# A change to a kernel

A Trainium2 kernel in Tile. Each change is traced through the code before it is run; then its result is given, and at the end why.

## The inputs

From the reference program:

~~~python
D_MODEL = 1024
BATCH = 1
SEQ = 512
DEPTH = 2
DEC_BATCH = 8
DEC_SEQ = 1
PAST_LEN = 2048
PAGE_SIZE = 128
N_A_LAYERS = DEPTH // 2
N_B_LAYERS = DEPTH - N_A_LAYERS
POOL_WINDOWS = (2, 4, 8, 16)
N_POOL_GROUPS = len(POOL_WINDOWS)
POOL_GROUP = D_MODEL // N_POOL_GROUPS
POOL_BUF = max(POOL_WINDOWS) - 1
HEAD_DIM = 64
N_HEADS = D_MODEL // HEAD_DIM
N_KV_HEADS = 4
GROUP = N_HEADS // N_KV_HEADS
KV_DIM = N_KV_HEADS * HEAD_DIM
WINDOW = 128
BLOCK = WINDOW
ROT_DIM = HEAD_DIM // 4
ROPE_THETA = 500000.0
D_FF = 2816
EPS = 1e-5
kernel_name = 'yoco_pool_swa_sink_macaron_step'
_drawn_inputs = setup_inputs
def setup_inputs(seed: int = 0) -> dict:
    key = jax.random.key(seed)
    ks = jax.random.split(key, 20)
    f32 = jnp.float32
    wb = min(WINDOW, PAST_LEN)
    nrm = lambda k, s, sc: jax.random.normal(k, s, f32) * sc
    return {
        'x_prompt': nrm(ks[0], (BATCH, SEQ, D_MODEL), 1.0),
        'x_sample': nrm(ks[1], (DEC_BATCH, DEC_SEQ, D_MODEL), 1.0),
        'state_pool': nrm(ks[2], (N_A_LAYERS, DEC_BATCH, POOL_BUF, D_MODEL), 1.0),
        'cache_k_win': nrm(ks[3], (DEC_BATCH, wb, N_KV_HEADS, HEAD_DIM), 1.0),
        'cache_v_win': nrm(ks[4], (DEC_BATCH, wb, N_KV_HEADS, HEAD_DIM), 1.0),
        'norm_g': 1.0 + nrm(ks[5], (DEPTH, 3, D_MODEL), 0.05),
        'ffn_w_gate': nrm(ks[6], (DEPTH, 2, D_MODEL, D_FF), D_MODEL ** -0.5),
        'ffn_w_up': nrm(ks[7], (DEPTH, 2, D_MODEL, D_FF), D_MODEL ** -0.5),
        'ffn_w_down': nrm(ks[8], (DEPTH, 2, D_FF, D_MODEL), D_FF ** -0.5),
        'pool_w': nrm(ks[9], (N_A_LAYERS, N_POOL_GROUPS, POOL_GROUP, POOL_GROUP), POOL_GROUP ** -0.5),
        'pool_scale': 1.0 + nrm(ks[10], (N_A_LAYERS, D_MODEL), 0.1),
        'kv_norm_g': 1.0 + nrm(ks[11], (D_MODEL,), 0.05),
        'w_kv': nrm(ks[12], (D_MODEL, 2 * KV_DIM), D_MODEL ** -0.5),
        'w_q': nrm(ks[13], (N_B_LAYERS, D_MODEL, N_HEADS * HEAD_DIM), D_MODEL ** -0.5),
        'w_o': nrm(ks[14], (N_B_LAYERS, N_HEADS * HEAD_DIM, D_MODEL), (N_HEADS * HEAD_DIM) ** -0.5),
        'attn_sinks': nrm(ks[15], (N_B_LAYERS, N_HEADS), 0.5),
        'final_norm_g': 1.0 + nrm(ks[16], (D_MODEL,), 0.05),
    }
def setup_inputs(seed=0):
    import zlib
    import numpy as np
    out = dict(_drawn_inputs(seed))
    spreads = {}
    factors = {'attn_sinks': 8.0}
    for name, (base, spread) in spreads.items():
        noise = np.random.default_rng([zlib.crc32(name.encode()), seed]).standard_normal(out[name].shape)
        drawn = base * np.exp(spread * noise) if base else spread * noise
        out[name] = __import__('jax').numpy.asarray(drawn.astype(out[name].dtype))
    for name, factor in factors.items():
        out[name] = (out[name] * factor).astype(out[name].dtype)
    return out
~~~

## The kernel

This version passes the check below. Parts that the changes do not touch are left out, as marked.

~~~python
import math
from contextlib import ExitStack
import numpy as np
import concourse.bass as bass
import concourse.tile as tile
from concourse import mybir
from concourse.masks import make_identity
from concourse._compat import with_exitstack
F32 = mybir.dt.float32
F32R = mybir.dt.float32r
I32 = mybir.dt.int32
AF = mybir.ActivationFunctionType
ALU = mybir.AluOpType
AX = mybir.AxisListType
P = 128
D = 1024
KT = 8
FF = 2816
SP = 512
NS = 8
TOK = SP + NS
TW = TOK + NS
H = TOK // 2
PARTS = (8, 8, 6)
LAG = 2
VLAG = 3
NH = 3
NPL = (4, 3, 2, 3)
HD = 64
NB = SP // P
WINS = (2, 4, 8, 16)
EPS = 1e-5
PAST = 2048
NEG = -1.0e30
C_MASK = 0
C_COS = C_MASK + 512
C_SIN = C_COS + TOK
C_SEL = C_SIN + TOK
C_AB = C_SEL + 32
C_END = C_AB + 2
B_G = 0
B_S = 512
B_T = 520
B_W = 776
def shape_constants():
    c = np.zeros((P, C_END), np.float32)
    q = np.arange(P)[:, None]
# ... lines 48 to 71 left out
    for gi, w in enumerate(WINS):
# ... lines 73 to 76 left out
        for b in range(NS):
            band[112 + b, gi, B_S + b] = 1.0 / w - 1.0
            band[120 + b, gi, B_S + b] = 1.0 / w
    return c, band
def rows(raw):
    return raw.rearrange("p k c -> p (k c)").rearrange("p (r k c) -> p r k c", r=2, k=KT)
class Weights:
    def __init__(self, nc, rawp, splp, chunks_ahead, ahead):
        self.nc, self.rawp, self.splp = nc, rawp, splp
        self.ca, self.ahead = chunks_ahead, ahead
        self.chunks, self.items = [], []
        self.nl = self.na = self.ns = self.ng = 0
        self.late = None
        self.pin = lambda ins: ins
    def chunk(self, *dmas):
        self.chunks.append([list(dmas), None, None])
        return len(self.chunks) - 1
    def piece(self, ch, view):
        self.items.append([ch, view, None])
    def last(self):
        if self.late is not None:
            self.piece(*self.late)
            self.late = None
    def load(self, i):
        while self.nl <= min(i, len(self.chunks) - 1):
            self.begin(len(self.chunks[self.nl][0]))
            self.nl += 1
    def begin(self, n):
        c = self.chunks[self.nl]
        if c[1] is None:
            c[1] = self.rawp.tile([P, KT, 256], F32, tag="raw", name=f"raw{self.nl}")
        for f in c[0][:n]:
            f(c[1])
        c[0] = c[0][n:]
    def add_up(self, i):
        while self.na <= min(i, len(self.chunks) - 1):
            c = self.chunks[self.na]
            if c[2]:
                c[2](c[1])
            self.na += 1
    def sums(self, ch, again):
        G, V, tmp = self.nc.gpsimd, self.nc.vector, {}
        def blk(raw, r, c):
            return rows(raw)[:, r - 1, 4 * c - 4 : 4 * c, :]
        def loaded(raw):
            s1 = self.splp.tile([P, 4, P], F32, tag="S", name="S", bufs=4)
            tmp[1] = s1
            again(s1)
            G.dma_start(s1, blk(raw, 2, 2), accum_op=ALU.add)
            G.dma_start(blk(raw, 2, 1), blk(raw, 1, 1), accum_op=ALU.add)
        self.chunks[ch][2] = loaded
        def s2(raw):
            V.tensor_tensor(blk(raw, 1, 1), blk(raw, 1, 1), tmp[1], op=ALU.add)
            return blk(raw, 1, 1)
        def s4(raw):
            V.tensor_tensor(blk(raw, 1, 2), blk(raw, 1, 2), blk(raw, 1, 1), op=ALU.add)
            return blk(raw, 1, 2)
        self.piece(ch, lambda raw: blk(raw, 1, 1))
        self.piece(ch, lambda raw: tmp[1])
        self.last()
        self.piece(ch, s2)
        self.piece(ch, lambda raw: blk(raw, 1, 2))
        self.piece(ch, s4)
        self.piece(ch, lambda raw: blk(raw, 2, 1))
        self.late = (ch, lambda raw: blk(raw, 2, 2))
    def _split(self, i):
        nc = self.nc
        while self.ns <= min(i, len(self.items) - 1):
            it = self.items[self.ns]
            self.load(it[0])
            self.add_up(it[0])
            src = it[1](self.chunks[it[0]][1])
            n = src.shape[1]
            wh = self.splp.tile([P, 4, P], F32R, tag="wh", name="wh")
            wl = self.splp.tile([P, 4, P], F32R, tag="wl", name="wl")
            dh, dl = wh[:, :n, :], wl[:, :n, :]
            if len(src.shape) == 4:
                dh = dh.rearrange("p k (e d) -> p k e d", e=2)
                dl = dl.rearrange("p k (e d) -> p k e d", e=2)
            self.pin(nc.scalar.activation(dh, src, AF.Copy))
            self.pin(nc.vector.tensor_tensor(dl, src, dh.bitcast(F32), op=ALU.subtract))
            it[2] = (wh, wl)
            held = any(c < it[0] for c, _, _ in self.items[self.ns + 1 : self.ns + 3])
            self.load(it[0] + self.ca - held)
            self.add_up(it[0] + 1)
            self.ns += 1
    def get(self):
        self._split(self.ng)
        w = self.items[self.ng][2]
        self.ng += 1
        return w
    def prefetch(self):
        self._split(self.ng - 1 + self.ahead)
@with_exitstack
def yoco_step(ctx, tc, ins, outs):
    nc = tc.nc
    (x_prompt, x_sample, state_pool, cache_k, cache_v, norm_g, w_gate, w_up, w_down, pool_w, pool_scale,
     kv_norm_g, w_kv, w_q, w_o, attn_sinks, final_norm_g, consts, bands) = ins
    y_prompt, y_sample, pool_prompt, pool_sample, k_win_p, v_win_p, k_win_s, v_win_s = outs
    V, S, T = nc.vector, nc.scalar, nc.tensor
    cp = ctx.enter_context(tc.tile_pool(name="cp", bufs=1))
    big = ctx.enter_context(tc.tile_pool(name="big", bufs=8))
    rawp = ctx.enter_context(tc.tile_pool(name="rawp", bufs=3))
    splp = ctx.enter_context(tc.tile_pool(name="splp", bufs=6))
    psp = ctx.enter_context(tc.tile_pool(name="psp", bufs=4, space=bass.MemoryType.PSUM))
    cnt = [0]
    def duo():
        cnt[0] += 1
        return psp.tile([P, 2, 512], F32, tag="ps", name=f"ps{cnt[0]}")
    def ps():
        return duo()[:, 0, :]
    def pair(tags, shape, dtype=F32R):
        return tuple(big.tile(shape, dtype, tag=t, name=t) for t in tags)
    XX, TT, HH = ("xh", "xl"), ("th", "tl"), ("hh", "hl")
    def split(dst, src, scale=None):
        hi, lo = dst
        if scale is None:
            S.activation(hi, src, AF.Copy)
            V.tensor_tensor(lo, src, hi.bitcast(F32), op=ALU.subtract)
        else:
            S.activation(hi, src, AF.Copy, scale=scale)
            V.scalar_tensor_tensor(lo, src, scale, hi.bitcast(F32), op0=ALU.mult, op1=ALU.subtract)
    def later(ins):
        return tc.keep_in_program_order(ins)
    W = Weights(nc, rawp, splp, 2, 5)
    def ld(dst, src):
        return lambda raw: later(nc.sync.dma_start(dst(raw), src))
    def plain(ch, kt, col):
        n = (kt + 1) // 2
        for k0, k1 in ((0, n), (n, kt)):
            W.piece(ch, lambda raw, k0=k0, k1=k1: raw[:, k0:k1, col : col + P])
            W.last()
    def plan_ffn(l, f):
        g3 = w_gate[l, f].rearrange("(k p) c -> p k c", p=P)
        u3 = w_up[l, f].rearrange("(k p) c -> p k c", p=P)
        d3 = w_down[l, f].rearrange("(k p) c -> p k c", p=P)
        t0 = 0
        for n in PARTS:
            for j in range(t0, t0 + n):
                c = slice(j * P, (j + 1) * P)
                cuts = ((0, 4), (4, 8)) if (l, f, j) == (0, 0, 0) else ((0, 8),)
                ch = W.chunk(
                    *[
                        ld(lambda raw, k=k, o=o: rows(raw)[:, o, k[0] : k[1], :], w3[:, k[0] : k[1], c])
                        for k in cuts
                        for o, w3 in ((0, g3), (1, u3))
                    ]
                )
                if j < NPL[2 * l + f]:
                    for k0 in (0, 4):
                        for o in (0, 1):
                            W.piece(ch, lambda raw, k0=k0, o=o: rows(raw)[:, o, k0 : k0 + 4, :])
                else:
                    W.sums(ch, ld(lambda t: t, u3[:, :4, c]))
            for c in range(4):
                ch = W.chunk(ld(lambda raw, n=n: raw[:, :n, :], d3[:, t0 : t0 + n, c * 256 : (c + 1) * 256]))
                plain(ch, n, 0)
                plain(ch, n, P)
            t0 += n
    plan_ffn(0, 0)
    plan_ffn(0, 1)
    kv3 = w_kv.rearrange("(k p) c -> p k c", p=P)
    for c in range(2):
        ch = W.chunk(ld(lambda raw: raw, kv3[:, :, c * 256 : (c + 1) * 256]))
        for k0 in (0, 4):
            for col in (0, P):
                W.piece(ch, lambda raw, k0=k0, col=col: raw[:, k0 : k0 + 4, col : col + P])
    plan_ffn(1, 0)
    wq5 = w_q[0].rearrange("(k p) (g e i d) -> p k g e i d", p=P, g=2, e=2, i=4)
    for t in range(0, 8, 2):
        gp, i = t // 4, t % 4
        ch = W.chunk(
            *[
                ld(
                    lambda raw, e=e: raw.rearrange("p k (e i d) -> p k e i d", e=2, i=2)[:, :, e],
                    wq5[:, :, gp, e, i : i + 2, :],
# ... lines 253 to 256 left out
        for j in range(2):
            for k0 in (0, 4):
                W.piece(
                    ch,
                    lambda raw, j=j, k0=k0: raw.rearrange("p k (e i d) -> p k e i d", e=2, i=2)[:, k0 : k0 + 4, :, j, :],
                )
    wo5 = w_o[0].rearrange("(g e i d) c -> e d g i c", g=2, e=2, i=4)
    for g in range(2):
        for c in range(2):
            half = lambda raw: raw.rearrange("p k c -> p (k c)").rearrange("p (k c) -> p k c", k=4)
            ch = W.chunk(
                *[
                    ld(
                        lambda raw, e=e: half(raw)[e * 64 : (e + 1) * 64],
                        wo5[e, :, g, :, c * 512 : (c + 1) * 512],
# ... lines 272 to 275 left out
            for m in range(4):
                W.piece(ch, lambda raw, m=m: half(raw)[:, :, m * P : (m + 1) * P])
    plan_ffn(1, 1)
    ident = cp.tile([P, P], F32, name="ident")
    make_identity(nc, ident)
    ones = cp.tile([P, P], F32, name="ones")
    V.memset(ones, 1.0)
    acc = cp.tile([P, TW], F32, name="acc")
    V.memset(acc[:, TOK:], 0.0)
    x = [cp.tile([P, TOK], F32, name=f"x{k}") for k in range(KT)]
    gT = cp.tile([P, 72], F32, name="gT")
    def gcol(n, k):
        return gT[:, n * 8 + k : n * 8 + k + 1]
    N_KV, N_FIN, N_PS = 6, 7, 8
    r_tok = cp.tile([P, 8], F32, name="r_tok")
    R = cp.tile([P, TOK], F32, name="R")
    def hcols(t, hf):
        return t[:, hf * H : (hf + 1) * H]
    def halves(t):
        return t.rearrange("p (h c) -> p h c", h=2)
    def square(k, pool, tag, order=lambda ins: ins):
        sq = pool.tile([P, TOK], F32, tag=tag, name="sq", bufs=1 if tag == "rp0" else 2)
        S.activation(sq, x[k], AF.Square)
        if k == 0:
            order(V.tensor_copy(acc[:, :TOK], sq))
        else:
            order(V.tensor_tensor(acc[:, :TOK], acc[:, :TOK], sq, op=ALU.add))
    pss_ = [None]
    nsb = [4]
    def rstd_tok(t0=0, t1=5):
        pss_[0] = duo()
        pss = pss_[0][:, 0, :]
        for t in range(t0, t1):
            lo = t * P if t < 4 else 400
            T.matmul(pss[:, t : t + 1], acc[:, lo : lo + P], ones[:, 0:1], start=True, stop=True)
        v, y, t_ = (cp.tile([P, 5], F32, tag=n, name=n)[:, t0:t1] for n in ("nv", "ny", "nt"))
# ... lines 312 to 314 left out
        for it in range(3):
            V.tensor_tensor(t_, y, y, op=ALU.mult)
            V.scalar_tensor_tensor(t_, t_, -0.5, v, op0=ALU.mult, op1=ALU.mult)
            o = r_tok[:, t0:t1] if it == 2 else y
            V.scalar_tensor_tensor(o, t_, 1.5, y, op0=ALU.add, op1=ALU.mult)
    def rstd_samples():
        pr2 = pss_[0][:, 0, 8 : 8 + NS]
        T.matmul(pr2, r_tok[:, 4:5].broadcast_to([P, P]), ident[:, 112:120], start=True, stop=True)
        S.copy(R[:, SP:], pr2)
    def rstd_all():
        pr, pr2 = pss_[0][:, 1, :], pss_[0][:, 0, 8 : 8 + NS]
        for t in range(4):
            T.matmul(
                pr[:, t * P : (t + 1) * P], r_tok[:, t : t + 1].broadcast_to([P, P]), ident, start=True, stop=True
            )
        T.matmul(pr2, r_tok[:, 4:5].broadcast_to([P, P]), ident[:, 112:120], start=True, stop=True)
        S.copy(R[:, :SP], pr)
        S.copy(R[:, SP:], pr2)
    def terms(w, xx):
        return ((w[0], xx[0]), (w[0], xx[1]), (w[1], xx[0]))
    def mm(w, kk, mov, banks, first, last, halves=(0, 1), pin=lambda ins: ins):
        for i, (a, b) in enumerate(terms(w, mov)):
            for hf in halves:
                ins = T.matmul(
                    banks[:, hf, :H],
                    a[:, kk, :],
                    hcols(b, hf),
                    start=(first and i == 0),
                    stop=(last and i == 2),
                )
                pin(ins)
    def mm_tile(mov, banks, prefetch=True):
        nk = len(mov)
        n = (nk + 1) // 2
        for k0, k1 in ((0, n), (n, nk)):
            w = W.get()
            if prefetch:
                W.prefetch()
            for k in range(k0, k1):
                mm(w, k - k0, mov[k], banks, k == 0, k == nk - 1)
    def product(mov, bank, more=False):
        w = W.get()
        W.prefetch()
        for kk in range(4):
            for i, (a, b) in enumerate(terms(w, mov[kk])):
                T.matmul(
                    bank[:, :H],
                    a[:, kk, :],
                    b,
                    start=(not more and kk == 0 and i == 0),
                    stop=(kk == 3 and i == 2),
                    skip_group_check=more,
                )
    def hidden(g, hs):
        hp = pair(hs.tags, [P, TOK])
        split(hp, g)
        hs.append(hp)
    class Hidden(list):
        def __init__(self, tags):
            self.tags = tags
    copied, there = [], [False]
    def known():
        there[0] = True
        while copied:
            copied.pop(0)()
    def plain_tile(tmp, mov, hs, hooks):
        pg, pu = duo(), duo()
        for k0 in (0, 4):
            for banks in (pg, pu):
                w = W.get()
                W.prefetch()
                for k in range(k0, k0 + 4):
                    mm(w, k - k0, mov[k], banks, k == 0, k == KT - 1)
                if hooks:
                    hooks.pop(0)()
        plain_end(tmp, pg, pu, hs)
    def plain_end(tmp, pg, pu, hs):
        g = tmp.tile([P, TOK], F32, tag="g", name="g")
        t = tmp.tile([P, TOK], F32, tag="t", name="t")
        if not there[0]:
            S.copy(halves(g), pg[:, :, :H])
            S.copy(halves(t), pu[:, :, :H])
            def rest():
                V.tensor_tensor(g, g, R, op=ALU.mult)
                S.activation(g, g, AF.Silu)
                V.scalar_tensor_tensor(g, t, -1.0, g, op0=ALU.mult, op1=ALU.mult)
                hidden(g, hs)
            copied.append(rest)
        else:
            V.tensor_tensor(halves(g), pg[:, :, :H], halves(R), op=ALU.mult)
            S.activation(t, g, AF.Silu)
# ... lines 406 to 408 left out
    def finish():
        if unfinished:
            unfinished.pop()()
    def strassen_tile(tmp, xx, tt, hs):
        B = lambda src, ks, hf: [tuple(hcols(z, hf) for z in src[k]) for k in ks]
        lo, up = range(4), range(4, 8)
        g = tmp.tile([P, TOK], F32, tag="g", name="g")
        t = tmp.tile([P, TOK], F32, tag="t", name="t")
        sa = tmp.tile([P, TOK], F32, tag="sa", name="sa")
        sb = tmp.tile([P, H], F32, tag="sb", name="sb", bufs=nsb[0])
# ... lines 419 to 433 left out
        def rest():
            V.tensor_tensor(hcols(g, 1), sb, hcols(t, 1), op=ALU.mult)
            product(B(tt, up, 1), a, True)
            V.tensor_tensor(hcols(g, 0), a[:, :H], hcols(t, 0), op=ALU.mult)
            hidden(g, hs)
        unfinished.append(rest)
    def sums(tmp, n, tt):
        for k in range(4):
            xa = tmp.tile([P, TOK], F32, tag="sa", name="xa")
            xb = tmp.tile([P, TOK], F32, tag="sa", name="xb")
            for kk, xn in ((k, xa), (k + 4, xb)):
                S.activation(xn, x[kk], AF.Copy, scale=gcol(n, kk))
            t12 = tmp.tile([P, TOK], F32, tag="sb", name="t12", bufs=nsb[0])
            t34 = tmp.tile([P, TOK], F32, tag="sb", name="t34", bufs=nsb[0])
            b11, b12, b21, b22 = hcols(xa, 0), hcols(xa, 1), hcols(xb, 0), hcols(xb, 1)
            t1, t2, t3, t4 = hcols(t12, 0), hcols(t12, 1), hcols(t34, 0), hcols(t34, 1)
            later(V.tensor_tensor(t1, b11, b12, op=ALU.subtract))
            V.scalar_tensor_tensor(t2, t1, -1.0, b22, op0=ALU.mult, op1=ALU.subtract)
            tt[k] = pair(TT, [P, TOK])
            split(tt[k], t12)
            yield
            later(V.tensor_tensor(t3, b22, b12, op=ALU.subtract))
            V.scalar_tensor_tensor(t4, t2, -1.0, b21, op0=ALU.mult, op1=ALU.subtract)
            tt[k + 4] = pair(TT, [P, TOK])
            split(tt[k + 4], t34)
            yield
    def ffn(fi, tmp, mov, hooks, tt, tags, after, before_last=None, first=None, by_halves=None):
        j = 0
        for pi, n in enumerate(PARTS):
            last = pi == len(PARTS) - 1
            hs = Hidden(tags)
            for _ in range(n):
                if j == 0 and first is not None:
                    plain_end(tmp, *first, hs)
                elif j < NPL[fi]:
                    plain_tile(tmp, mov, hs, hooks)
                else:
                    while hooks:
                        hooks.pop(0)()
                    strassen_tile(tmp, mov, tt, hs)
                j += 1
            nk = (n + 1) // 2
            rest = NH if last and by_halves is not None else 0
            def add(m, bank, hfs):
                c = slice(hfs[0] * H, (hfs[-1] + 1) * H)
                u = tmp.tile([P, TOK], F32, tag="sb", name="u", bufs=nsb[0])[:, c]
                parts = lambda z: z.rearrange("p (h c) -> p h c", c=H)
                V.tensor_tensor(parts(u), bank[:, hfs[0] : hfs[-1] + 1, :H], parts(R[:, c]), op=ALU.mult)
                V.scalar_tensor_tensor(x[m][:, c], u, -0.5, x[m][:, c], op0=ALU.mult, op1=ALU.add)
            banks = {m: duo() for m in (0, 1)}
            late = []
            for m in (0, 1):
                for k0, k1 in ((0, nk), (nk, n)):
                    w = W.get()
                    for k in range(k0, min(k1, n - 1)):
                        mm(w, k - k0, hs[k], banks[m], k == 0, False)
                    finish()
                late.append((w, m))
            for w, m in late:
                mm(w, n - 1 - nk, hs[n - 1], banks[m], False, True)
            W.prefetch()
            for m in range(KT - rest):
                if m > 1:
                    banks[m] = duo()
                    mm_tile(hs, banks[m])
                add(m, banks[m], (0, 1))
                if last:
                    if before_last is not None:
                        next(before_last, None)
                    after(m)
            ws = {}
            for hf in range(2 if rest else 0):
                for m in range(KT - rest, KT):
                    if not hf:
                        banks[m] = duo()
                        ws[m] = W.get(), W.get()
                    for k in range(n):
                        mm(ws[m][k // nk], k % nk, hs[k], banks[m], k == 0, k == n - 1, (hf,))
                    add(m, banks[m], (hf,))
                    by_halves(m, hf)
    def ff_pool():
        return tc.tile_pool(name="ff", bufs=2)
    def deferred(n, tmp, tag, tags, lst, w=TOK):
        def f(k):
            z = pair(tags, [P, w])
            split(tuple(a[:, :TOK] for a in z), x[k], gcol(n, k))
            lst.append(z)
            square(k, tmp, tag)
        return f
    def start_hooks(tmp, n, tt, late):
        steps = sums(tmp, n, tt)
        step = lambda: next(steps, None)
        there[0] = False
        none = lambda: None
        def norm():
            rstd_tok()
            step()
        def norm_all():
            rstd_all()
            known()
        return [none] * late + [norm, none, norm_all] + [step] * 7
    mov1 = []
    with ff_pool() as tmp:
        xv = x_prompt[0].rearrange("(b p) c -> p b c", p=P)
        xt = {}
        def load_x(eng, c, b2):
            xt[c, b2] = big.tile([P, 2, 256], F32, tag=TT[b2], name="xt")
            later(eng.dma_start(xt[c, b2], xv[:, 2 * b2 : 2 * b2 + 2, c * 256 : (c + 1) * 256]))
        grow = tmp.tile([48, P], F32, tag="g", name="grow")
        grow2 = tmp.tile([24, P], F32, tag="g", name="grow2")
        later(nc.scalar.dma_start(grow, norm_g.rearrange("l n (k p) -> (l n k) p", p=P)))
        xs = [big.tile([NS, 512], F32, tag=t, name="xs") for t in HH]
        for i in range(2):
            later(nc.scalar.dma_start(xs[i], x_sample[:, 0, i * 512 : (i + 1) * 512]))
        for b2 in range(2):
            load_x(nc.sync, 0, b2)
        W.begin(2)
        warm = cp.tile([P, 1], F32, name="warm")
        later(S.activation(warm, ones[:, 0:1], AF.Square))
        for b2 in range(2):
            load_x(nc.scalar, 1, b2)
        for b2 in range(2):
            load_x(nc.sync, 2, b2)
        W.load(0)
        for b2 in range(2):
            load_x(nc.sync, 3, b2)
        W.load(2)
        nc.gpsimd.dma_start(grow2[0:8, :], kv_norm_g.rearrange("(k p) -> k p", p=P))
        nc.gpsimd.dma_start(grow2[8:16, :], final_norm_g.rearrange("(k p) -> k p", p=P))
        nc.gpsimd.dma_start(grow2[16:24, :], pool_scale.rearrange("l (k p) -> (l k) p", p=P))
        sinks = cp.tile([P, 64], F32, name="sinks")
        nsinks = cp.tile([P, 64], F32, name="nsinks")
        sink_s = cp.tile([P, 2], F32, name="sink_s")
        sraw = cp.tile([P, 16], F32, name="sraw")
        mov0, tt = [], {}
        pd = duo()
        for i in range(7):
            later(T.matmul(pd[:, 1, :P], ones, ones, start=True, stop=True))
        later(T.transpose(pd[:, 0, :48], grow, ident[:48, :48]))
        later(S.copy(gT[:, :48], pd[:, 0, :48]))
        def x_tile(k):
            pd = duo()
            for b in range(NB):
                src = xt[k // 2, b // 2][:, b % 2, (k % 2) * P : (k % 2 + 1) * P]
                later(T.transpose(pd[:, 0, b * P : (b + 1) * P], src, ident))
            src = xs[k // 4][:, (k % 4) * P : (k % 4 + 1) * P]
            later(T.transpose(pd[:, 1, :NS], src, ident[:NS, :NS]))
            px = pd.rearrange("p b c -> p (b c)")[:, :TOK]
            xh, xl = pair(XX, [P, TOK])
            later(S.activation(xh, px, AF.Copy, scale=gcol(0, k)))
            later(V.scalar_tensor_tensor(xl, px, gcol(0, k), xh.bitcast(F32), op0=ALU.mult, op1=ALU.subtract))
            mov0.append((xh, xl))
            def copy():
                if k % 2:
                    later(S.copy(x[k], px))
                else:
                    later(V.tensor_copy(x[k], px))
            return copy
        W.pin = later
        first = duo(), duo()
        copies = [x_tile(0)]
        ws = [W.get()]
        copies.append(x_tile(1))
        ws.append(W.get())
        for k in range(KT):
            if k == 3:
                ws = [ws[0], ws[1], W.get(), W.get()]
            for o, banks in enumerate(first):
                mm(ws[k // 4 * 2 + o], k % 4, mov0[k], banks, k == 0, k == KT - 1, pin=later)
                if not o:
                    copies.pop(0)()
                    if k + 2 < KT:
                        copies.append(x_tile(k + 2))
            if k > 4:
                W.prefetch()
        W.pin = lambda ins: ins
        for k in range(KT):
            square(k, tmp, "g")
        pd = duo()
        T.transpose(pd[:, 0, 48:72], grow2, ident[:24, :24])
        S.copy(gT[:, 48:], pd[:, 0, 48:72])
        prep = {}
        sel = cp.tile([P, 34], F32, name="sel")
        sts = cp.tile([P, KT, NS], F32, name="sts")
        def pool_prep():
            wp3 = pool_w[0].rearrange("g (k p) c -> p (g k) c", p=P)
            def raw(shape, src):
                r = splp.tile(shape, F32, tag="S", name="pr", bufs=4)
                nc.scalar.dma_start(r, src)
                return r
            st = [raw([120, 512], state_pool[0, :, :, i * 512 : (i + 1) * 512].rearrange("b r c -> (b r) c")) for i in (0, 1)]
            nc.scalar.dma_start(sel, consts[:, C_SEL : C_SEL + 34])
            pst = ps()
# ... lines 627 to 637 left out
            for i in range(4):
                raws.append(raw([P, 2, 256], wp3[:, 2 * i : 2 * i + 2, :]))
            for i in range(4):
                prep["w", i] = pair(TT, [P, 2, 256])
                split(prep["w", i], raws[i])
                raws.append(raw([P, 512], bands[:, i, :512]))
                yield
            for i in range(4):
                G = big.tile([P, B_T], F32R, tag="th", name="G")
                S.activation(G[:, :512], raws[4 + i], AF.Copy)
                prep["G", i] = G
                raws.append(raw([P, B_W - 512], bands[:, i, 512:]))
            yield
            for i in range(4):
                S.activation(prep["G", i][:, 512:], raws[8 + i][:, : B_T - 512], AF.Copy)
                bt = big.tile([P, 2, 256], F32R, tag="tl", name="bt")
# ... lines 654 to 657 left out
        after = deferred(1, tmp, "g", XX, mov1, TW)
        ffn(0, tmp, mov0, start_hooks(tmp, 0, tt, 2), tt, HH, after, pool_prep(), first)
    with tc.tile_pool(name="pm", bufs=2) as pm:
        for k in range(KT):
            split(tuple(z[:, TOK:TW] for z in mov1[k]), sts[:, k, :])
        tok0 = (0, 128, 256, 384, 400)
        r5 = pm.tile([P, 1], F32, name="r5", bufs=1)
        def zt(gi):
            pd = duo()
            banks = [pd[:, 0, :], pd[:, 1, :], ps()]
            wh, wl = prep["w", gi]
            views = []
            for tau in range(5):
                o = banks[tau // 2][:, (tau % 2) * 256 : (tau % 2) * 256 + 256]
                views.append(o)
                n = 0
                for kk in range(2):
                    xh, xl = mov1[2 * gi + kk]
                    s = slice(tok0[tau], tok0[tau] + P)
                    for a, b in ((xh, wh), (xh, wl), (xl, wh)):
                        T.matmul(o, a[:, s], b[:, kk, :], start=(n == 0), stop=(n == 5))
                        n += 1
            return views
        def zt_evac(views):
            zh = pm.tile([P, 5, 256], F32R, tag="zh", name="zh")
            zl = pm.tile([P, 5, 256], F32R, tag="zl", name="zl")
            for tau in range(5):
                split((zh[:, tau, :], zl[:, tau, :]), views[tau], r_tok[:, tau : tau + 1] if tau < 4 else r5)
            return zh, zl
        def band(gi, zz):
            zh, zl = zz
            Gt, (th, tl) = prep["G", gi], (prep["T", gi][:, 0, :], prep["T", gi][:, 1, :])
            G = lambda c: Gt[:, B_G + c : B_G + c + 256]
            for mi in range(2):
# ... lines 692 to 697 left out
                for half, lst in ((0, pl), (1, pr)):
                    for i, (tau, z, b) in enumerate(lst):
                        T.matmul(
# ... lines 701 to 703 left out
                            start=(i == 0),
                            stop=(i == len(lst) - 1),
                        )
                bs = Gt[:, B_S : B_S + NS]
# ... lines 708 to 716 left out
                split(z, x[m], gcol(2, m))
                mov2.append(z)
        mov2 = []
        hx = pm.tile([P, KT, P], F32, name="hx", bufs=1)
# ... lines 721 to 738 left out
        for a in range(2):
# ... lines 740 to 742 left out
            hrow = splp.tile([120, 512], F32, tag="S", name="hrow", bufs=4)
# ... lines 744 to 748 left out
    with ff_pool() as tmp:
        later(nc.sync.dma_start(pool_sample[0, :, 0:14, :], state_pool[0, :, 1:15, :]))
        for dst, src in ((k_win_s, cache_k), (v_win_s, cache_v)):
            later(
                nc.sync.dma_start(
                    dst[:, 0:127].rearrange("b s g d -> b s (g d)"), src[:, 1:128].rearrange("b s g d -> b s (g d)")
                )
            )
        later(nc.sync.dma_start(sraw, attn_sinks.broadcast_to([P, 16])))
        for b in range(NS):
            later(nc.sync.dma_start(sink_s[b * 16 : (b + 1) * 16, 0:1], attn_sinks.rearrange("l h -> h l")))
        tt = {}
        ffn(1, tmp, mov2, start_hooks(tmp, 2, tt, 2), tt, HH, deferred(N_KV, tmp, "g", XX, movk))
    kvs = ExitStack()
    kvp = kvs.enter_context(tc.tile_pool(name="kvp", bufs=1))
    kT = [kvp.tile([P, TOK], F32, tag="kT", name=f"kT{g}", bufs=2) for g in range(2)]
    vtok = kvp.tile([P, NB, 256], F32, name="vtok")
    knew = kvp.tile([NS, 256], F32, name="knew")
    vnew = kvp.tile([NS, 256], F32, name="vnew")
    swap = [i + 8 if i < 8 else i - 8 if i < 16 else i for i in range(32)]
    def rope(out, banks, cosr, sinr, pool, tags):
        n = 1 if tags[0] == "rp0" else 2
        raw = pool.tile([P, TOK], F32, tag=tags[0], name="rp0", bufs=n)
        sw = pool.tile([P, TOK], F32, tag=tags[1], name="rp1", bufs=n)
        S.copy(halves(raw), banks[:, :, :H])
        V.tensor_tensor(out, raw, cosr, op=ALU.mult)
        V.stream_shuffle(sw, raw, swap)
        V.tensor_tensor(sw, sw, sinr, op=ALU.mult)
        V.tensor_tensor(out, out, sw, op=ALU.add)
    mov4 = []
    nsb[0] = 3
    with ff_pool() as tmp:
# ... lines 781 to 787 left out
        cs = rawp.tile([P, 2, TOK], F32, tag="raw", name="cs")
        nc.scalar.dma_start(cs.rearrange("p a t -> p (a t)"), consts[:, C_COS : C_COS + 2 * TOK])
        def kv_pass(after):
            banks = [duo() for _ in range(2)]
            for k0 in (0, 4):
                ws = [W.get(), W.get()]
                W.prefetch()
                for k in range(k0, k0 + 4):
                    for w, bk in zip(ws, banks):
                        mm(w, k - k0, movk[k], bk, k == 0, k == KT - 1)
                    after(k)
            return banks
        def during_k(k):
            if k == 1:
                rstd_tok()
            if k == 3:
                rstd_all()
        mov3, tt = [], {}
        steps = sums(tmp, 3, tt)
        def during_v(k):
            mov3.append(pair(HH, [P, TOK]))
            split(mov3[k], x[k], gcol(3, k))
            if k >= 4:
                next(steps)
# ... lines 812 to 817 left out
        vT = [tmp.tile([P, TOK], F32, tag="g", name="vT") for g in range(2)]
        for g in range(2):
            V.tensor_tensor(halves(vT[g]), vb[g][:, :, :H], halves(R), op=ALU.mult)
        def outputs():
            win = tmp.tile([P, 256], F32, tag="t", name="win")
# ... lines 823 to 829 left out
            nc.gpsimd.dma_start(k_win_s[:, 127].rearrange("b g d -> b (g d)"), knew)
            for b2 in range(2):
                pv = ps()
                for b in (2 * b2, 2 * b2 + 1):
                    for g in range(2):
                        o = (b % 2) * 256 + g * P
                        T.transpose(pv[:, o : o + P], vT[g][:, b * P : (b + 1) * P], ident)
                S.copy(vtok[:, 2 * b2 : 2 * b2 + 2, :], pv.rearrange("p (b c) -> p b c", b=2))
            nc.gpsimd.dma_start(v_win_p[0].rearrange("s g d -> s (g d)"), vtok[:, 3, :])
            pvs = ps()
# ... lines 840 to 844 left out
        def attention_prep():
            for i in range(4):
                kc.append(splp.tile([P, 2, 256], F32, tag="S", name="kc", bufs=4))
                later(nc.sync.dma_start(kc[i], cache_k[2 * i : 2 * i + 2].rearrange("b s g d -> s b (g d)")))
                nc.gpsimd.dma_start(kc[i][0:1], knew[2 * i : 2 * i + 2, :])
            yield
            for i in range(4):
                z = pair(("tl", "tl"), [P, SP])
                if i < 2:
                    kk.append(z)
                    split(z, kT[i][:, :SP])
                else:
                    vv.append(tuple(a.rearrange("p (b c) -> p b c", b=2) for a in z))
                    split(vv[-1], vtok[:, 2 * i - 4 : 2 * i - 2, :])
                if i:
# ... lines 860 to 867 left out
        hooks = [step, outputs] + [step] * 4
        ffn(2, tmp, mov3, hooks, tt, XX, deferred(4, tmp, "g", HH, mov4), attention_prep())
    nsb[0] = 4
    mov5, mov6 = [], []
    with tc.tile_pool(name="at", bufs=2) as at:
        cst = at.tile([P, 512], F32, name="cst", bufs=1)
        nc.scalar.dma_start(cst, consts[:, C_MASK : C_MASK + 512])
        csq = rawp.tile([P, 2, TOK], F32, tag="raw", name="csq")
        nc.scalar.dma_start(csq.rearrange("p a t -> p (a t)"), consts[:, C_COS : C_COS + 2 * TOK])
        cosq, sinq = csq[:, 0, :], csq[:, 1, :]
        qz = [at.tile([P, 2, 4, NS], F32, name=f"qz{g}", bufs=1) for g in range(2)]
        for g in range(2):
            nc.gpsimd.memset(qz[g], 0.0)
        r8 = at.tile([P, NB], F32, name="r8", bufs=1)
        nr8 = at.tile([P, NB, 2], F32, name="nr8", bufs=1)
        oS = at.tile([P, KT, NS], F32, name="oS", bufs=1)
        oT = [big.tile([P, SP], F32, tag="th", name="oT") for t in range(KT)]
        def q_half(banks, k0):
            w = W.get()
            W.prefetch()
            for k in range(k0, k0 + 4):
                mm(w, k - k0, mov4[k], banks, k == 0, k == KT - 1)
        def q_evac(t, banks):
            qT = at.tile([P, TOK], F32, tag="qT", name="qT", bufs=1)
            rope(qT, banks, cosq, sinq, at, ("rp0", "rp1"))
            qq = pair(XX, [P, SP])
            split(qq, qT[:, :SP])
            for e in range(2):
                rows = slice(e * 64, e * 64 + 64)
                V.tensor_copy(qz[t // 4][rows, e, t % 4, :], qT[rows, SP:])
            return qq
        class Unit:
            def __init__(self, t, h):
                self.t, self.h = t, h
                self.bs = (2 * h, 2 * h + 1)
# ... lines 903 to 917 left out
            def softmax(self):
                c0 = self.t * 8 + self.h * 4
                mx, nm, es, den = (at.tile([P, 4], F32, tag=n, name=n) for n in ("mx", "nm", "es", "den"))
                self.sms = []
                for bi, b in enumerate(self.bs):
                    if (2 * self.t + self.h) % 3 < 2:
                        sm = at.tile([P, 512], F32, tag="sm", name="sm", bufs=4)
                    else:
                        sm = kvp.tile([P, TOK], F32, tag="kT", name="sm", bufs=2)
# ... lines 927 to 1008 left out
        def q_part(t, h):
            if h == 0:
                qb[t] = duo()
            q_half(qb[t], 4 * h)
# ... lines 1013 to 1022 left out
        rs8 = at.tile([P, NS], F32, name="rs8", bufs=1)
# ... lines 1024 to 1030 left out
        prT = at.tile([P, P], F32, name="prT", bufs=1)
        sT = at.tile([P, P], F32, name="sT", bufs=1)
# ... lines 1033 to 1046 left out
        def sample_softmax():
            pd = ps()
            T.transpose(pd[:, :P], sT, ident)
            smx = at.tile([P, 4], F32, name="smx", bufs=1)
            pr = at.tile([P, P], F32, name="pr", bufs=1)
# ... lines 1052 to 1059 left out
        def sample_turn(pr):
            pk = ps()
            T.transpose(pk[:, :P], pr, ident)
            V.tensor_copy(prT, pk[:, :P])
# ... lines 1064 to 1080 left out
        def o_split():
            t = len(mov5)
            z = pair(HH, [P, TOK])
            split(tuple(a[:, :SP] for a in z), oT[t])
            mov5.append(z)
        def o_samples(t):
            split(tuple(a[:, SP:TOK] for a in mov5[t]), oS[:, t, :])
        parts = {}
        def o_part(m, k0, halves_=(0, 1), after=None):
            if m not in parts:
                parts[m] = duo(), W.get()
                W.prefetch()
            bank, w = parts[m]
            for k in range(k0, k0 + 4):
                mm(w, k - k0, mov5[k], bank, k == k0, k == k0 + 3, halves_)
            if halves_[-1] == 1:
                V.tensor_tensor(halves(x[m]), bank[:, :, :H], halves(x[m]), op=ALU.add)
                del parts[m]
                if after is not None:
                    after(m)
        pr_s, vc = [], []
        def load_values():
            vc.append(rawp.tile([P, NS, 256], F32, tag="raw", name="vc"))
            later(nc.sync.dma_start(vc[0], cache_v.rearrange("b s g d -> s b (g d)")))
            nc.gpsimd.dma_start(vc[0][0:1], vnew)
# ... lines 1106 to 1149 left out
    with ff_pool() as tmp:
        tt = {}
        yt = [tmp.tile([P, 4, 512], F32, name="yt", bufs=1)]
        ys = []
        xgs, waiting = {}, []
        def turn(k, t0=0, t1=5):
# ... lines 1156 to 1161 left out
            if k == 4 and len(yt) < 2:
                yt.append(rawp.tile([P, 4, 512], F32, tag="raw", name="yt1"))
            if t1 > 4 and k % 4 == 0:
                ys.append(big.tile([P, 512], F32, tag=XX[k // 4], name="ys"))
# ... lines 1166 to 1172 left out
        def scaled(k, c):
            if k not in xgs:
                xgs[k] = tmp.tile([P, TOK], F32, tag=("t", "sa")[k % 2], name="xg")
            S.activation(xgs[k][:, c], x[k][:, c], AF.Copy, scale=gcol(N_FIN, k))
        def final_after(k):
            square(k, tmp, "g")
            scaled(k, slice(0, TOK))
            waiting.append(k)
            if len(waiting) > 2:
                turn(waiting.pop(0))
        def store(tiles):
# ... lines 1184 to 1197 left out
        def final_half(k, hf):
            c = slice(hf * H, (hf + 1) * H)
            sq = tmp.tile([P, TOK], F32, tag="g", name="sq")
            S.activation(sq[:, c], x[k][:, c], AF.Square)
            V.tensor_tensor(acc[:, c], acc[:, c], sq[:, c], op=ALU.add)
            scaled(k, c)
            if not hf and waiting:
                turn(waiting.pop(0))
            if (k, hf) > (KT - NH, 0) and not hf:
# ... lines 1207 to 1214 left out
        ffn(3, tmp, mov6, start_hooks(tmp, 5, tt, 1), tt, HH, final_after, by_halves=final_half)
# ... lines 1216 to 1218 left out
_INS = ['x_prompt', 'x_sample', 'state_pool', 'cache_k_win', 'cache_v_win', 'norm_g', 'ffn_w_gate', 'ffn_w_up',
        'ffn_w_down', 'pool_w', 'pool_scale', 'kv_norm_g', 'w_kv', 'w_q', 'w_o', 'attn_sinks', 'final_norm_g']
_OUTS = [((1, 512, 1024), 'float32'), ((8, 1, 1024), 'float32'), ((1, 1, 15, 1024), 'float32'),
         ((1, 8, 15, 1024), 'float32'), ((1, 128, 4, 64), 'float32'), ((1, 128, 4, 64), 'float32'),
         ((8, 128, 4, 64), 'float32'), ((8, 128, 4, 64), 'float32')]
def kernel(**inputs):
# ... lines 1225 to 1232 left out
    for name, a in given.items():
        arrays[f"in_{name}_dram"] = a
        args.append(nc.dram_tensor(f"in_{name}_dram", a.shape, mybir.dt.from_np(a.dtype), kind="ExternalInput").ap())
    outs = []
    for i, (shape, dtype) in enumerate(_OUTS):
        dt = mybir.dt.from_np(np.dtype(dtype))
        outs.append(nc.dram_tensor(f"out_{i}_dram", shape, dt, kind="ExternalOutput").ap())
# ... lines 1240 to 1244 left out
~~~

## The check

Each version is built for the chip and then run in the instruction-level simulator with its race detector on. The run must end, and the outputs must be finite and agree with the reference within bounds. A version can fail by a data race, a semaphore race, a deadlock, NaN or inf, wrong values, a read of memory that it has not written, or a refusal by the build. The simulator fills memory that was never written with NaN and refuses most reads of bytes that still belong to an earlier tile. Tile gives a tile its slot at its first write; tiles of one tag take their slots in the order in which the code first writes them, while other ready work may be reordered; a deadlock over slots is found when the kernel is built.

## Change 1, to the kernel above

~~~diff
--- before.py
+++ after.py
@@ -26,6 +26,7 @@
 VLAG = 3
 NH = 3
 NPL = (4, 3, 2, 3)
+FIRST = ((0, 2), (2, 4), (4, 8))
 HD = 64
 NB = SP // P
 WINS = (2, 4, 8, 16)
@@ -139,7 +140,7 @@
         self.piece(ch, s4)
         self.piece(ch, lambda raw: blk(raw, 2, 1))
         self.late = (ch, lambda raw: blk(raw, 2, 2))
-    def _split(self, i):
+    def ready(self, i):
         nc = self.nc
         while self.ns <= min(i, len(self.items) - 1):
             it = self.items[self.ns]
@@ -161,12 +162,12 @@
             self.add_up(it[0] + 1)
             self.ns += 1
     def get(self):
-        self._split(self.ng)
+        self.ready(self.ng)
         w = self.items[self.ng][2]
         self.ng += 1
         return w
     def prefetch(self):
-        self._split(self.ng - 1 + self.ahead)
+        self.ready(self.ng - 1 + self.ahead)
 @with_exitstack
 def yoco_step(ctx, tc, ins, outs):
     nc = tc.nc
@@ -199,8 +200,8 @@
     def later(ins):
         return tc.keep_in_program_order(ins)
     W = Weights(nc, rawp, splp, 2, 5)
-    def ld(dst, src):
-        return lambda raw: later(nc.sync.dma_start(dst(raw), src))
+    def ld(dst, src, eng=nc.sync):
+        return lambda raw: later(eng.dma_start(dst(raw), src))
     def plain(ch, kt, col):
         n = (kt + 1) // 2
         for k0, k1 in ((0, n), (n, kt)):
@@ -214,18 +215,22 @@
         for n in PARTS:
             for j in range(t0, t0 + n):
                 c = slice(j * P, (j + 1) * P)
-                cuts = ((0, 4), (4, 8)) if (l, f, j) == (0, 0, 0) else ((0, 8),)
+                cuts = FIRST if (l, f, j) == (0, 0, 0) else ((0, 8),)
                 ch = W.chunk(
                     *[
-                        ld(lambda raw, k=k, o=o: rows(raw)[:, o, k[0] : k[1], :], w3[:, k[0] : k[1], c])
+                        ld(
+                            lambda raw, k=k, o=o: rows(raw)[:, o, k[0] : k[1], :],
+                            w3[:, k[0] : k[1], c],
+                            nc.scalar if len(cuts) > 1 and o == 0 and k[1] <= 4 else nc.sync,
+                        )
                         for k in cuts
                         for o, w3 in ((0, g3), (1, u3))
                     ]
                 )
                 if j < NPL[2 * l + f]:
-                    for k0 in (0, 4):
+                    for k0, k1 in cuts if len(cuts) > 1 else ((0, 4), (4, 8)):
                         for o in (0, 1):
-                            W.piece(ch, lambda raw, k0=k0, o=o: rows(raw)[:, o, k0 : k0 + 4, :])
+                            W.piece(ch, lambda raw, k0=k0, k1=k1, o=o: rows(raw)[:, o, k0:k1, :])
                 else:
                     W.sums(ch, ld(lambda t: t, u3[:, :4, c]))
             for c in range(4):
@@ -536,27 +541,30 @@
     with ff_pool() as tmp:
         xv = x_prompt[0].rearrange("(b p) c -> p b c", p=P)
         xt = {}
-        def load_x(eng, c, b2):
+        def load_x(c, b2):
             xt[c, b2] = big.tile([P, 2, 256], F32, tag=TT[b2], name="xt")
-            later(eng.dma_start(xt[c, b2], xv[:, 2 * b2 : 2 * b2 + 2, c * 256 : (c + 1) * 256]))
+            later(nc.sync.dma_start(xt[c, b2], xv[:, 2 * b2 : 2 * b2 + 2, c * 256 : (c + 1) * 256]))
+        def load_x1(k):
+            xt[0, k] = big.tile([P, NB, P], F32, tag=TT[k], name="xt")
+            later(nc.sync.dma_start(xt[0, k], xv[:, :, k * P : (k + 1) * P]))
         grow = tmp.tile([48, P], F32, tag="g", name="grow")
         grow2 = tmp.tile([24, P], F32, tag="g", name="grow2")
+        xs = [big.tile([NS, 512], F32, tag=t, name="xs") for t in HH]
+        warm = cp.tile([P, 1], F32, name="warm")
+        load_x1(0)
         later(nc.scalar.dma_start(grow, norm_g.rearrange("l n (k p) -> (l n k) p", p=P)))
-        xs = [big.tile([NS, 512], F32, tag=t, name="xs") for t in HH]
-        for i in range(2):
-            later(nc.scalar.dma_start(xs[i], x_sample[:, 0, i * 512 : (i + 1) * 512]))
-        for b2 in range(2):
-            load_x(nc.sync, 0, b2)
         W.begin(2)
-        warm = cp.tile([P, 1], F32, name="warm")
+        later(nc.scalar.dma_start(xs[0], x_sample[:, 0, :512]))
+        load_x1(1)
+        W.begin(2)
+        later(nc.scalar.dma_start(xs[1], x_sample[:, 0, 512:]))
         later(S.activation(warm, ones[:, 0:1], AF.Square))
         for b2 in range(2):
-            load_x(nc.scalar, 1, b2)
-        for b2 in range(2):
-            load_x(nc.sync, 2, b2)
+            load_x(1, b2)
         W.load(0)
-        for b2 in range(2):
-            load_x(nc.sync, 3, b2)
+        for c in (2, 3):
+            for b2 in range(2):
+                load_x(c, b2)
         W.load(2)
         nc.gpsimd.dma_start(grow2[0:8, :], kv_norm_g.rearrange("(k p) -> k p", p=P))
         nc.gpsimd.dma_start(grow2[8:16, :], final_norm_g.rearrange("(k p) -> k p", p=P))
@@ -567,14 +575,17 @@
         sraw = cp.tile([P, 16], F32, name="sraw")
         mov0, tt = [], {}
         pd = duo()
-        for i in range(7):
+        for i in range(9):
             later(T.matmul(pd[:, 1, :P], ones, ones, start=True, stop=True))
         later(T.transpose(pd[:, 0, :48], grow, ident[:48, :48]))
         later(S.copy(gT[:, :48], pd[:, 0, :48]))
         def x_tile(k):
             pd = duo()
             for b in range(NB):
-                src = xt[k // 2, b // 2][:, b % 2, (k % 2) * P : (k % 2 + 1) * P]
+                if k < 2:
+                    src = xt[0, k][:, b, :]
+                else:
+                    src = xt[k // 2, b // 2][:, b % 2, (k % 2) * P : (k % 2 + 1) * P]
                 later(T.transpose(pd[:, 0, b * P : (b + 1) * P], src, ident))
             src = xs[k // 4][:, (k % 4) * P : (k % 4 + 1) * P]
             later(T.transpose(pd[:, 1, :NS], src, ident[:NS, :NS]))
@@ -591,21 +602,29 @@
             return copy
         W.pin = later
         first = duo(), duo()
+        ws = {}
+        def weights(i):
+            k0, k1 = FIRST[i]
+            two = [(W.get(), k0) for o in range(2)]
+            for k in range(k0, k1):
+                ws[k] = two
+        ws_g = (W.get(), 0)
         copies = [x_tile(0)]
-        ws = [W.get()]
+        ws[0] = ws[1] = [ws_g, (W.get(), 0)]
         copies.append(x_tile(1))
-        ws.append(W.get())
         for k in range(KT):
-            if k == 3:
-                ws = [ws[0], ws[1], W.get(), W.get()]
+            if k in (1, 3):
+                weights((k + 1) // 2)
             for o, banks in enumerate(first):
-                mm(ws[k // 4 * 2 + o], k % 4, mov0[k], banks, k == 0, k == KT - 1, pin=later)
+                w, k0 = ws[k][o]
+                mm(w, k - k0, mov0[k], banks, k == 0, k == KT - 1, pin=later)
                 if not o:
                     copies.pop(0)()
                     if k + 2 < KT:
                         copies.append(x_tile(k + 2))
-            if k > 4:
-                W.prefetch()
+            if k == 5:
+                W.ready(W.ng + 3)
+        W.prefetch()
         W.pin = lambda ins: ins
         for k in range(KT):
             square(k, tmp, "g")
~~~

### Trace

1. The diff, in order.
   - `FIRST`: three cuts of the first gate/up chunk.
   - `_split` becomes `ready`; `get` and `prefetch` call it.
   - `ld` gains `eng`.
   - `plan_ffn`: chunk 0 has 6 DMAs and 6 pieces instead of 4 and 4 (tags `raw`, `wh`, `wl`), with two DMAs on the scalar queue.
   - `load_x1`: two tiles `[P, NB, P]` on tags `th` and `tl`; DMA order changes and `W.begin(2)` runs twice.
   - Warm-up matmuls go from 7 to 9 in `pd[:, 1, :P]`.
   - `x_tile` picks its source by `k < 2`.
   - The opening loop uses a dict `ws`, `weights(i)`, one `W.ready(W.ng + 3)` at k=5, and one `W.prefetch()` after the loop.

2. Rename. `_split` had two callers, in `get` and `prefetch`, and both are changed. The new outside call uses `W.ready`, and no printed line still names `_split`.

3. Chunk 0's DMA list. The order is g(0,2), u(0,2), g(2,4), u(2,4), g(4,8), u(4,8). The engine expression and `w3[...]` are arguments, evaluated when `ld` is called, while `k` and `o` are lambda defaults, so no late binding can swap them. `nc.scalar` gets g(0,2) and g(2,4), and the other four go to sync. Scalar and sync both issue HWDGE transfers, and these are plain fp32 copies with no cast, which the Trainium skill allows there.

4. Is all of chunk 0 written? First `W.begin(2)`: `c[1] is None`, so raw0 is made, two DMAs run and four remain. Second: two more run into the same tile and two remain. `W.load(0)`: `nl` is 0, `begin(len(...))` runs the last two, and `nl` becomes 1. `W.load(2)` then issues chunks 1 and 2. Every k-tile of both halves of raw0 gets exactly one write. The two queues write disjoint slices, and the splits that read them are traced afterwards, so Tile's dependencies carry the completion waits.

5. Pieces of width 2. For items 0 to 3, `src` is `[P, 2, 128]`, so n=2 and `dh` and `dl` are the first two of four blocks in `wh` and `wl`. Blocks 2 and 3 are never written. Does any matmul read them? `ws[0]` and `ws[1]` carry k0=0, giving kk 0 and 1. `weights(1)` runs at k=1, since (1+1)//2=1, and sets `ws[2]` and `ws[3]` with k0=2: kk 0 and 1. `weights(2)` runs at k=3 and sets `ws[4..7]` with k0=4: kk 0 to 3 of items 4 and 5, which are full width. No unwritten block is read.

6. Gate and up order. Items alternate g, u. `ws_g` is item 0 and the next `get` is item 1, so `ws[0]` is [g, u]. `weights` fetches o=0 then o=1 from the same alternation. `first[0]` takes gate and `first[1]` takes up, as `plain_end(tmp, *first, hs)` expects. Starts are at k=0 and stops at k=7, once per bank; splitting the weights adds no second start.

7. Slots of `wh` and `wl` (6 each). Items 0 to 5 fill all six. At k=5, `ng` is 6, so `ready(9)` splits items 6 to 9 into the slots of items 0 to 3. Their last readers are k=1 for items 0, 1 and k=3 for items 2, 3, all traced earlier. After the loop `prefetch` is `ready(6-1+5)=ready(10)`; item 10 needs item 4's slot, whose last reader is k=7, also traced earlier. No pinned split waits on a matmul that comes after it in the program.

8. Slots of `raw` (3). Item 0 calls `load(2)`, already done. Item 6 is chunk 1's first piece and calls `load(3)`, which takes raw0's slot; raw0's readers are the splits of items 0 to 5, all earlier. Item 10 belongs to chunk 2 and calls `load(4)`, which takes chunk 1's slot after items 6 to 9 have been split. `held` only tests for a smaller chunk index in the next two items, and there is none. Chunks 1 to 3 are plain because `NPL[0]` is 4, so `add_up` has no function to run. After the loop `ng` is 6 with 11 items split, five ahead, so the later `get`/`prefetch` rhythm is in step.

9. Can the pinned ACT order stall on itself? Its queue begins with the DMAs grow, g(0,2), xs[0], g(2,4), xs[1], then the `warm` activation, all into fresh slots. Next come the copy of gT, the split of item 0, xh(0), item 1, xh(1). At k=0 x_tile(2) is traced; at k=1 the splits of items 2 and 3 precede the k=1 matmuls. Those splits need only chunk 0's second pair of loads. At k=3 items 4 and 5 need g(4,8) and u(4,8), issued on sync by `W.load(0)` ahead of any slot-waiting DMA. At k=5 x_tile(7) is traced before `ready(9)`. No cycle appears.

10. PSUM tag `ps`, 4 slots by first write: pd, x0, x1, first[0], then x2 into pd's slot after gT's copy, then first[1] into x0's slot after x0's copy, traced just before by `copies.pop(0)()`. x3 follows x1's copy at k=1. The moved `get` calls write no PSUM. Nine warm-up matmuls write the same region on one engine, and their bank half is never read.

11. `xt`. `load_x1(0)` and `(1)` fill `xt[0,0]` and `xt[0,1]` with `[P, 4, 128]`: 512 floats, as in `[P, 2, 256]`. With c=1 to 3 each of `th` and `tl` gets four tiles in eight slots. `x_tile(0)` reads `xt[0,0][:, b, :]`, rows of block b and columns 0..127; x_tile(1) reads columns 128..255. `x_tile(2)` reads `xt[1,0]` and `xt[1,1]`, and x_tile(7) reads `xt[3,*]`. Each is loaded earlier in the program. `xs[0]` serves k 0 to 3 and `xs[1]` k 4 to 7, both written.

12. Names. The loop rebinds `w` and `k0` in `yoco_step`; the printed piece lambdas bind `k0` by default, and `weights` keeps its own `k0, k1`. `FIRST` is global and does not collide with the local `first`. `warm`, `xs` and `grow` are declared before use; moving a declaration allocates nothing until its first write. `W.pin` is reset after the extra prefetch.

13. Weighing. The riskiest new access is the half-filled weight tile of items 0 to 3, closed by `mm(w, k - k0, ...)` staying at kk 0 and 1; the six slots held by items 0 to 5 are closed by deferring `ready(9)` to k=5 and item 10 until after the loop. The left-out lines are not touched by the change. The forecast is that the version passes.

Verdict before the run: it passes the check (chance of passing: 92 in 100).

### Result

The version passed the check. It also gave the right result on a Trainium2 chip.

## Why change 1 passed

A near version deadlocked:

~~~text
DeadlockException: Deadlock detected!
Tile ps11_344 (needed by I-345, InstMatmult from kernel.py::589) is waiting for a slot of tag 'ps' of pool 'psp' (bufs=4); all of that tag's slots are held by ps10_295, ps2_150, ps3_151, ps9_272.
Tile wh_330 (needed by I-332, InstActivation from kernel.py::157) is waiting for a slot of tag 'wh' (without tag= or offset=, a tile's tag is its name) of pool 'splp' (bufs=6); all of that tag's slots are held by wh_257, wh_261, wh_311, wh_318, wh_322, wh_326.
Tile xa_690 (needed by I-692, InstActivation from kernel.py::450) is waiting for a slot of tag 'sa' of pool 'ff' (bufs=2); all of that tag's slots are held by xa_526, xb_527.
[cut]
~~~

From that version to this one:

~~~diff
--- before.py
+++ after.py
@@ -141,5 +141,5 @@
         self.piece(ch, lambda raw: blk(raw, 2, 1))
         self.late = (ch, lambda raw: blk(raw, 2, 2))
-    def _split(self, i):
+    def ready(self, i):
         nc = self.nc
         while self.ns <= min(i, len(self.items) - 1):
@@ -163,10 +163,10 @@
             self.ns += 1
     def get(self):
-        self._split(self.ng)
+        self.ready(self.ng)
         w = self.items[self.ng][2]
         self.ng += 1
         return w
     def prefetch(self):
-        self._split(self.ng - 1 + self.ahead)
+        self.ready(self.ng - 1 + self.ahead)
 @with_exitstack
 def yoco_step(ctx, tc, ins, outs):
@@ -623,6 +623,7 @@
                     if k + 2 < KT:
                         copies.append(x_tile(k + 2))
-            if k > 3:
-                W.prefetch()
+            if k == 5:
+                W.ready(W.ng + 3)
+        W.prefetch()
         W.pin = lambda ins: ins
         for k in range(KT):
~~~

The tightest place is the six-slot tag `wh` while `W.pin` is `later`. Items 0 to 5 fill the six slots. `if k == 5:` with `W.ready(W.ng + 3)` is `ready(9)`: items 6 to 9 take the slots of items 0 to 3, last read at k=1 and k=3, so every pinned split waits only on earlier matmuls. Item 10 is split by the `W.prefetch()` after the loop, when the k=7 readers of items 4 and 5 are already traced.

The near version had `if k > 3:` and `W.prefetch()`, which is `ready(10)` at k=4. Item 10 then waited for a slot of item 4 or 5. This matches `wh_330`, with all six slots held: likely items 4 and 5 (`wh_257`, `wh_261`) and 6 to 9. Its pinned `S.activation` stood on ScalarE ahead of the x5 `S.copy` and of x7's `xh`, both traced at k=5. Counting `duo()` calls, `ps11_344` is x7 and `ps9_272` is x5: x7 waits for that copy, and the k=7 matmuls need x7. That closes the cycle. The rule, from the code and the message: a pinned instruction must not wait for a slot whose last reader depends on something pinned behind it on its own engine. The `xa_690` wait is likely downstream.

The trace in hindsight. Step 7 decided it: six slots, `ready(9)` confined to the slots of items 0 to 3, and item 10 left until after the k=7 matmuls. Step 10's `ps` order agrees with the names in the message. The result settles the half-filled `wh` tiles of items 0 to 3 and the order of the scalar-queue loads. Whether moving the old `W.prefetch()` to k=5 alone would have cleared the deadlock is not run.

To carry over. When prefetched splits are kept in program order inside a loop, count the tiles per tag: the split that reuses a slot must not be pinned ahead of same-engine work that the slot's last reader still needs.
